# A change to a kernel

A Trainium2 kernel in Tile for eight cores. Each change is traced through the code before it is run; then its result is given, and at the end why.

## The inputs

From the reference program:

~~~python
D_MODEL = 1024
BATCH = 1
SEQ = 512
DEPTH = 1
N_HEADS = 8
HEAD_DIM = 64
ATTN_WIDTH = N_HEADS * HEAD_DIM
MOBA_BLOCK = 256
MOBA_TOPK = 3
MOBA_Q_CHUNK = 64
POOL_WINDOWS = (2, 4, 8, 16)
POOL_GROUPS = len(POOL_WINDOWS)
POOL_WIDTH = D_MODEL // 2
POOL_GROUP_WIDTH = POOL_WIDTH // POOL_GROUPS
N_BRANCHES = 2
IN_WIDTH = 3 * ATTN_WIDTH + POOL_WIDTH + N_BRANCHES * D_MODEL
REL_BUCKETS = 32
REL_MAX_DIST = 128
N_EXPERT_GROUPS = 4
EXPERTS_PER_GROUP = 8
N_EXPERTS = N_EXPERT_GROUPS * EXPERTS_PER_GROUP
EXPERT_TOPK = 2
D_EXPERT = D_MODEL // 2
N_MOD = 6
EPS = 1e-6
NEG_INF = -1e30
kernel_name = "hybrid_moba_pool_hmoe_adaln_block"
_drawn_inputs = setup_float32
def setup_float32(seed: int = 0) -> dict:
    key = jax.random.key(0)
    ks = jax.random.split(key, 22)
    f32 = jnp.float32
    D = D_MODEL
    PGW = POOL_GROUP_WIDTH
    def nrm(k, shape, s):
        return jax.random.normal(k, shape, f32) * s
    return {
        "x": nrm(ks[0], (BATCH, SEQ, D), 1.0),
        "c": nrm(ks[1], (BATCH, D), 1.0),
        "w_ada": nrm(ks[2], (DEPTH, D, N_MOD * D), 0.5 * D ** -0.5),
        "b_ada": nrm(ks[3], (DEPTH, N_MOD * D), 0.02),
        "norm1_g": 1.0 + nrm(ks[4], (DEPTH, D), 0.05),
        "w_in": nrm(ks[5], (DEPTH, D, IN_WIDTH), D ** -0.5),
        "b_gate": nrm(ks[6], (DEPTH, N_BRANCHES * D), 0.02),
        "rel_bias": nrm(ks[7], (REL_BUCKETS, N_HEADS), 0.5),
        "pool_w": nrm(ks[8], (DEPTH, POOL_GROUPS, PGW, PGW), PGW ** -0.5),
        "pool_scale": 1.0 + nrm(ks[9], (DEPTH, POOL_WIDTH), 0.1),
        "w_branch_attn": nrm(ks[10], (DEPTH, ATTN_WIDTH, D), ATTN_WIDTH ** -0.5),
        "w_branch_pool": nrm(ks[11], (DEPTH, POOL_WIDTH, D), POOL_WIDTH ** -0.5),
        "w_out": nrm(ks[12], (DEPTH, D, D), D ** -0.5),
        "norm2_g": 1.0 + nrm(ks[13], (DEPTH, D), 0.05),
        "w_router_group": nrm(ks[14], (DEPTH, D, N_EXPERT_GROUPS), D ** -0.5),
        "b_router_group": nrm(ks[15], (DEPTH, N_EXPERT_GROUPS), 0.01),
        "w_router_expert": nrm(ks[16], (DEPTH, D, N_EXPERTS), D ** -0.5),
        "b_router_expert": nrm(ks[17], (DEPTH, N_EXPERTS), 0.01),
        "w_expert_gate": nrm(ks[18], (DEPTH, N_EXPERTS, D, D_EXPERT), D ** -0.5),
        "w_expert_up": nrm(ks[19], (DEPTH, N_EXPERTS, D, D_EXPERT), D ** -0.5),
        "w_expert_down": nrm(ks[20], (DEPTH, N_EXPERTS, D_EXPERT, D), D_EXPERT ** -0.5),
        "norm_f_g": 1.0 + nrm(ks[21], (D,), 0.05),
    }
def setup_float32(seed=0):
    import zlib
    import numpy as np
    out = dict(_drawn_inputs(seed))
    spreads = {}
    factors = {'b_ada': 3.203,
     'norm1_g': 4.895,
     'b_gate': 8.0,
     'rel_bias': 4.289,
     'pool_scale': 3.345,
     'norm2_g': 3.212,
     'b_router_group': 26.183,
     'b_router_expert': 8.0}
    for name, (base, spread) in spreads.items():
        noise = np.random.default_rng([zlib.crc32(name.encode()), seed]).standard_normal(out[name].shape)
        drawn = base * np.exp(spread * noise) if base else spread * noise
        out[name] = jnp.asarray(drawn.astype(out[name].dtype))
    for name, factor in factors.items():
        out[name] = (out[name] * factor).astype(out[name].dtype)
    return out
def setup_inputs():
    return {k: jnp.asarray(v).astype(jnp.bfloat16) for k, v in setup_float32(0).items()}
~~~

## The kernel

This version passes the check below. Parts that the changes do not touch are left out, as marked.

~~~python
import math
import numpy as np
import concourse.bass as bass
from concourse import mybir
DT = mybir.dt
F32, BF, FH = DT.float32, DT.bfloat16, DT.float16
AF = mybir.ActivationFunctionType
ALU = mybir.AluOpType
AX = mybir.AxisListType
GRP = [list(range(8))]
C = 64
def input_shard_spec():
# ... lines 13 to 17 left out
    large = 16 + (np.log(nf / np.float32(16)) / np.float32(math.log(8.0)) * np.float32(16)).astype(np.int32)
    return np.where(n < 16, n, np.minimum(large, 31))
def _consts():
    c = {}
    oh = np.zeros((32, 512), np.float32)
    m = np.arange(512)
    oh[_bucket(511 - m), m] = 1.0
    c["onehot"] = oh
    rc = np.zeros((8, 512), np.float32)
    cw = np.zeros((8, 4), np.float32)
    for r in range(8):
        w = (2, 4, 8, 16)[r // 2]
        rc[r] = 1.0 / np.minimum(np.arange(512) + 1, w)
        cw[r, 0:3] = [w >= 4, w >= 8, w >= 16]
    c["rc"], c["cw"] = rc, cw
    return c
def kernel(tc, ins, outs):
    nc = tc.nc
    out = outs[0]
    V, A, G, PE, SP = nc.vector, nc.scalar, nc.gpsimd, nc.tensor, nc.sync
    pid = nc.partition_id()
    npb = DT.np(BF) if hasattr(DT, "np") else None
    import ml_dtypes
    cs = _consts()
    dr = {"onehot": nc.inline_tensor(cs["onehot"].astype(ml_dtypes.bfloat16), name="c_onehot")}
    for k in ("rc", "cw"):
        dr[k] = nc.inline_tensor(cs[k], name="c_" + k)
    rsc = nc.dram_tensor("rsc", [640], BF)
    from contextlib import ExitStack
    st = ExitStack()
    with st:
# ... lines 49 to 57 stand in the diff
        wp = st.enter_context(tc.sbuf_pool(name="wp", bufs=1))
        early = e1.enter_context(tc.sbuf_pool(name="early", bufs=1))
        ident = ct([128, 128], BF, "ident")
        ones_ = ct([128, 128], BF, "onesb")
        onesb = ones_
        G.memset(onesb[:], 1.0)
        G.affine_select(ident[:], onesb[:], pattern=[[-1, 128]], compare_op=ALU.is_equal, fill=0.0, base=0, channel_multiplier=1)
        flip = early.tile([128, 128], BF, name="flip")
        G.affine_select(flip[:], onesb[:], pattern=[[1, 128]], compare_op=ALU.is_equal, fill=0.0, base=-127, channel_multiplier=1)
        tri = ct([128, 128], BF, "tri")
        G.affine_select(tri[:], onesb[:], pattern=[[1, 128]], compare_op=ALU.is_gt, fill=0.0, base=0, channel_multiplier=-1)
        iota = ct([128, C], F32, "iota")
        G.iota(iota[:], pattern=[[1, C]], base=0, channel_multiplier=0, allow_small_or_imprecise_dtypes=True)
        SYNC = mybir.DependencyInfo(mybir.DependencyClass.Sync, mybir.DependencyReason.DATA)
        chain = []
        def after(inst, on):
            tc.add_manual_dep(inst.ins, on.ins.name, SYNC, reason="load order")
        def big(dst, src):
            i = SP.dma_start(out=dst, in_=src)
            chain.append(i)
# ... lines 78 to 98 stand in the diff
        A.dma_start(out=onehot[:], in_=dr["onehot"][:, :])
# ... lines 100 to 116 stand in the diff
        G.memset(pwb[:], 0.0)
        for g in range(4):
            SP.dma_start(out=pwb[32 * g:32 * g + 32, :, 128 * g:128 * g + 128],
                         in_=ins["pool_w"][0, g].rearrange("(q t) n -> q t n", t=4))
# ... lines 121 to 128 stand in the diff
        SP.dma_start(out=wr[:, :, 4:36], in_=ins["w_router_expert"][0].rearrange("(k p) n -> p k n", p=128))
        SP.dma_start(out=brow[:, 0:4], in_=ins["b_router_group"][0:1, :].broadcast_to([64, 4]))
        SP.dma_start(out=brow[:, 4:36], in_=ins["b_router_expert"][0:1, :].broadcast_to([64, 32]))
        wo = wp.tile([128, 8, 1024], BF, name="wo")
        wov = ins["w_out"][0].rearrange("(k q) n -> q k n", q=128)
        for h in range(4):
            big(wo[:, 2 * h:2 * h + 2], wov[:, 2 * h:2 * h + 2])
        EW = {}
        def load_expert(e, pool):
            g = pool.tile([128, 8, 512], BF, name="eg%d" % e)
            u = pool.tile([128, 8, 512], BF, name="eu%d" % e)
            d = pool.tile([128, 4, 1024], BF, name="ed%d" % e)
            halves(g, ins["w_expert_gate"][0, e].rearrange("(k p) n -> p k n", p=128), 8)
            halves(u, ins["w_expert_up"][0, e].rearrange("(k p) n -> p k n", p=128), 8)
            halves(d, ins["w_expert_down"][0, e].rearrange("(k p) n -> p k n", p=128), 4)
            EW[e] = (g, u, d)
        for e in range(3):
            load_expert(e, xpool)
        sel = ct([128, 16], BF, "sel")
        with nc.allow_low_precision("0/1 values"):
            V.tensor_reduce(sel[:], ident[:].rearrange("p (a j) -> p j a", j=16), axis=AX.X, op=ALU.add)
        identf = ct([128, 128], F32, "identf")
# ... lines 151 to 192 stand in the diff
        V.reciprocal(rs[:], rs[:])
        xT = early.tile([128, 8, 512], BF, name="xT")
        for kk in range(4):
            tp = ps(BF)
            for h in range(2):
# ... lines 198 to 207 stand in the diff
            V.tensor_scalar(dg[:], identf[:], rs[:, t:t + 1], None, op0=ALU.mult)
            PE.matmul(rb[:, t * 128:t * 128 + 128], lhsT=onesf[:], rhs=dg[:], start=True, stop=True)
        rbc = early.tile([128, 512], F32, name="rbc")
# ... lines 211 to 216 stand in the diff
        V.memset(rrow[:], -1e30)
        V.tensor_copy(rrow[:, 0:512], rp[0:1, 0:512])
        A.dma_start(out=rsc[:].rearrange("(a b) -> a b", a=1), in_=rrow[:])
        tb = early.tile([128, 512], BF, name="tb")
        A.dma_start(out=tb[:], in_=bass.AP(rsc, 0, [[1, 128], [1, 512]]))
        V.tensor_scalar(wqk[:, :, 0, :], wqk[:, :, 0, :], 0.125, None, op0=ALU.mult)
        wh = early.tile([128, 8, 512], FH, name="wh", tag="xw")
# ... lines 224 to 232 stand in the diff
        bp = ps()
        for b in range(4):
            for k in range(8):
                w = wqk[:, k].rearrange("p a b -> p (a b)")[:, 128 * b:128 * b + 128] if b < 2 else wz[:, k, 128 * b - 256:128 * b - 128]
                PE.matmul(bp[:, 2 * b:2 * b + 2], lhsT=w, rhs=sh[:, k, :], start=(k == 0), stop=(k == 7))
        bc = early.tile([128, 4], F32, name="bc")
        V.tensor_reduce(bc[:], bp[:, 0:8].rearrange("p (n t) -> p n t", t=2), axis=AX.X, op=ALU.add)
        V.tensor_tensor(bc[:, 2:4], bc[:, 2:4], vt[:, 84:86], op=ALU.add)
        V.tensor_scalar(bc[:, 2:4], bc[:, 2:4], 0.5, None, op0=ALU.mult)
        def proj(b, two):
            p = ps()
            n = 16 if two else 8
            i = 0
            for k in range(8):
                for w in ((wh, wl) if two else (wh,)):
                    PE.matmul(p[:], lhsT=w[:, k, 128 * b:128 * b + 128], rhs=xT[:, k, :], start=(i == 0), stop=(i == n - 1))
                    i += 1
            t = early.tile([128, 512], F32, name="t%d" % b, tag="t", bufs=2)
            V.tensor_tensor(t[:], p[:], rbc[:], op=ALU.mult)
            return t
        t0 = proj(0, True)
        QS = early.tile([128, 512], FH, name="QS")
        KS = early.tile([128, 512], FH, name="KS")
        KL = early.tile([64, 512], FH, name="KL")
        A.activation(QS[0:64, :], t0[0:64, :], AF.Identity, bias=bc[0:64, 0:1])
        A.activation(KS[64:128, :], t0[64:128, :], AF.Identity, bias=bc[64:128, 0:1])
        V.scalar_tensor_tensor(QS[64:128, :], t0[0:64, :], bc[0:64, 0:1], QS[0:64, :], op0=ALU.add, op1=ALU.subtract)
        V.scalar_tensor_tensor(KL[:], t0[64:128, :], bc[64:128, 0:1], KS[64:128, :], op0=ALU.add, op1=ALU.subtract)
        G.tensor_copy(KS[0:64, :], KS[64:128, :])
# ... lines 262 to 270 stand in the diff
        vS = early.tile([128, 256], FH, name="vS")
        V.tensor_copy(vS[:], vp[:, 0:256])
# ... lines 273 to 279 stand in the diff
            PE.matmul(s[:, 0:n], lhsT=QS[0:64, qs], rhs=KL[:, 0:n], start=False, stop=True)
            mx = early.tile([128, 1], F32, name="mx%d" % i)
            V.tensor_reduce(mx[:], s[:, 0:n], axis=AX.X, op=ALU.max, negate=True)
            P = early.tile([128, 512], FH, name="P%d" % i, tag="P", bufs=2)
            P32 = early.tile([128, 512], F32, name="Pf%d" % i, tag="Pf", bufs=2)
            sm = early.tile([128, 1], F32, name="sm%d" % i)
            A.activation(P32[:, 0:n], s[:, 0:n], AF.Exp, bias=mx[:], accum_out=sm[:])
            V.reciprocal(sm[:], sm[:])
            V.tensor_scalar(P[:, 0:n], P32[:, 0:n], sm[:], None, op0=ALU.mult)
# ... lines 289 to 316 stand in the diff
            A.activation(gt[:, b - 2, :], t[:], AF.Tanh, scale=0.5, bias=bc[:, b:b + 1])
        gr = wp.tile([128, 16, 64], F32, name="gr")
        drx = wp.tile([128, 4, 64], F32, name="drx")
        orx = wp.tile([128, 4, 64], FH, name="orx")
        def a2a(dst, src, pat, **kw):
            with tc.collective(replica_groups=GRP, shared_outs=[dst], sems=1) as cc:
                inc = cc.remote_dma_broadcast_einops(dst, src, remote_sem=cc.sems[0], **{kw.pop("form", "rearrange"): pat}, **kw)
                cc.wait_inc(cc.sems[0], inc, acquire=[dst])
# ... lines 325 to 330 stand in the diff
        e1 = ExitStack()
        early = e1.enter_context(tc.sbuf_pool(name="mid", bufs=1, reuse_waits="tile"))
        modB = ct([128, 32], F32, "modB")
        V.tensor_tensor(modB[:], mB[:].rearrange("p r n -> p (r n)"), vt[:, 24:56], op=ALU.add)
# ... lines 335 to 340 stand in the diff
            hi = early.tile(list(src.shape), FH, name=name + "h")
            lo = early.tile(list(src.shape), FH, name=name + "l")
            s = 1.0 if scale is None else scale
            V.tensor_scalar(hi[:], src, s, None, op0=ALU.mult)
            V.scalar_tensor_tensor(lo[:], src, s, hi[:], op0=ALU.mult, op1=ALU.subtract)
            return hi, lo
        dh, dl = split(drx[:], "d")
        pp = ps()
        for g in range(4):
            i = 0
            for t in range(4):
                for d in (dh, dl):
                    PE.matmul(pp[:, 64 * g:64 * g + 64], lhsT=pwb[:, t, 128 * g:128 * g + 128], rhs=d[:, t, :], start=(i == 0), stop=(i == 7))
                    i += 1
        pl = early.tile([128, 4, 64], F32, name="pl")
        V.tensor_tensor(pl[:], pp[:, 0:256].rearrange("p (g c) -> p g c", g=4), vt[:, 80:84].unsqueeze(2).broadcast_to([128, 4, 64]), op=ALU.mult)
        plh, pll = split(pl[:], "pl")
        yp = ps()
        for m in range(8):
# ... lines 360 to 366 stand in the diff
        ya = ps()
        for m in range(8):
# ... lines 369 to 421 stand in the diff
        gs = early.tile([64, 1], F32, name="gs")
        A.activation(ge[:], z[:, 0:4], AF.Exp, bias=gm[:], accum_out=gs[:])
        pen = early.tile([64, 4], F32, name="pen")
        V.tensor_scalar(pen[:], z[:, 0:4], gm[:], 0.0, op0=ALU.add, op1=ALU.is_lt)
        V.tensor_scalar(pen[:], pen[:], -1e30, None, op0=ALU.mult)
        zm = early.tile([64, 4, 8], F32, name="zm")
        V.tensor_tensor(zm[:], z[:, 4:36].rearrange("p (g e) -> p g e", g=4), pen[:].unsqueeze(2).broadcast_to([64, 4, 8]), op=ALU.add)
        zmf = zm[:].rearrange("p g e -> p (g e)")
        m8 = early.tile([64, 8], F32, name="m8")
        V.max(m8[:], zmf)
        nm = early.tile([64, 1], F32, name="nm")
        V.tensor_scalar(nm[:], m8[:, 0:1], -1.0, None, op0=ALU.mult)
        ee = early.tile([64, 32], F32, name="ee")
        A.activation(ee[:], zmf, AF.Exp, bias=nm[:])
        den = early.tile([64, 1], F32, name="den")
        em = early.tile([64, 32], F32, name="em")
        V.scalar_tensor_tensor(em[:], zmf, m8[:, 1:2], ee[:], op0=ALU.is_ge, op1=ALU.mult, accum_out=den[:])
        V.tensor_tensor(den[:], den[:], gs[:], op=ALU.mult)
        V.reciprocal(den[:], den[:])
        cmb = early.tile([64, 32], F32, name="cmb")
# ... lines 442 to 447 stand in the diff
        V.tensor_scalar(mk[:], w4[:], 0.0, None, op0=ALU.is_gt)
        cp = ps()
        for t in range(4):
            for j in range(t + 1):
                PE.matmul(cp[:, 4 * t:4 * t + 4], lhsT=(tri if j == t else onesb)[:], rhs=mk[:, j, :], start=(j == 0), stop=(j == t))
        pos = ct([128, 16], F32, "pos")
        off = ct([128, 16], F32, "off")
        V.tensor_scalar(off[:], mk[:].rearrange("p t e -> p (t e)"), -4096.0, 4096.0, op0=ALU.mult, op1=ALU.add)
# ... lines 456 to 462 stand in the diff
            V.tensor_tensor(S[:, t], iota[:].unsqueeze(1).broadcast_to([128, 4, C]), pos[:, 4 * t:4 * t + 4].unsqueeze(2).broadcast_to([128, 4, C]), op=ALU.is_equal)
            V.tensor_tensor(SW[:, t], S[:, t], w4[:, t, :].unsqueeze(2).broadcast_to([128, 4, C]), op=ALU.mult)
        xg = lp.tile([128, 8, 256], BF, name="xg")
        for m2 in range(4):
            p = ps()
# ... lines 468 to 479 stand in the diff
            for t in range(4):
                PE.transpose(tp[:, 128 * t:128 * t + 128], SW[:, t, 2 * pr:2 * pr + 2, :].rearrange("p e c -> p (e c)"), ident[:])
            V.tensor_copy(ST[:, pr, :], tp[:, 0:512])
        yS = lp.tile([128, 2, 1024], BF, name="yS")
        for pr in range(2):
            acts = []
            for e in (2 * pr, 2 * pr + 1):
                pg, pu = ps(), ps()
                for wt, p in ((EW[e][0], pg), (EW[e][1], pu)):
                    for f in range(4):
                        for k in range(8):
                            PE.matmul(p[:, C * f:C * f + C], lhsT=wt[:, k, 128 * f:128 * f + 128], rhs=xg[:, k, C * e:C * e + C], start=(k == 0), stop=(k == 7))
                th = lp.tile([128, 4 * C], F32, name="th%d" % e, tag="th", bufs=2)
                A.activation(th[:], pg[:, 0:4 * C], AF.Tanh, scale=0.5)
                sg = lp.tile([128, 4 * C], F32, name="sg%d" % e, tag="sg", bufs=2)
                V.scalar_tensor_tensor(sg[:], th[:], 1.0, pg[:, 0:4 * C], op0=ALU.add, op1=ALU.mult)
                ac = lp.tile([128, 4, C], BF, name="ac%d" % e)
                V.scalar_tensor_tensor(ac[:].rearrange("p f c -> p (f c)"), sg[:], 0.5, pu[:, 0:4 * C], op0=ALU.mult, op1=ALU.mult)
                acts.append((e, ac))
            for h in range(2):
                p = ps()
                for e, ac in acts:
# ... lines 502 to 529 stand in the diff
        v3 = lp.tile([64, 1], F32, name="v3")
        V.tensor_scalar(v3[:], s3[0:64, 0:1], 1.0 / 1024, 1e-6, op0=ALU.mult, op1=ALU.add)
        r3 = lp.tile([64, 1], F32, name="r3")
        A.activation(r3[:], v3[:], AF.Sqrt)
        V.reciprocal(r3[:], r3[:])
        fp = ps(BF)
        for m in range(8):
            PE.transpose(fp[0:64, 128 * m:128 * m + 128], xf[:, m, :], ident[:])
        fo = lp.tile([64, 1024], BF, name="fo")
        V.tensor_scalar(fo[:, 0:512], fp[0:64, 0:512], r3[:], None, op0=ALU.mult)
        A.activation(fo[:, 512:1024], fp[0:64, 512:1024], AF.Copy, scale=r3[:])
        fa = lp.tile([128, 4, 1024], BF, name="fa", tag="yf")
        a2a(fa[:], fo[:], "R (p t) f -> S (R p) t f", form="repeat", sizes=dict(t=4))
        SP.dma_start(out=out[0].rearrange("(q t) f -> q t f", t=4), in_=fa[:])
~~~

## The check

Each version is built for the chip and then run in the instruction-level simulator with its race detector on. The run must end, and the outputs must be finite and agree with the reference within bounds. A version can fail by a data race, a semaphore race, a deadlock, NaN or inf, wrong values, a read of memory that it has not written, or a refusal by the build. The simulator fills memory that was never written with NaN and refuses most reads of bytes that still belong to an earlier tile. Tile gives a tile its slot at its first write; tiles of one tag take their slots in the order in which the code first writes them, while other ready work may be reordered; a deadlock over slots is found when the kernel is built.

## Change 1, to the kernel above

~~~diff
--- before.py
+++ after.py
@@ -49,9 +49,8 @@
         cpool = st.enter_context(tc.sbuf_pool(name="cpool", bufs=1))
         xpool = st.enter_context(tc.sbuf_pool(name="xpool", bufs=1))
         psp = st.enter_context(tc.psum_pool(name="psp", bufs=8))
-        def ps(dt=F32, n=512, p=128):
-            full = psp.tile([128, 512 if dt == F32 else 1024], dt, name="ps", tag="ps")
-            return full
+        def ps(dt=F32, tag="ps"):
+            return psp.tile([128, 512 if dt == F32 else 1024], dt, name=tag, tag=tag, bufs={"ps": 5, "s": 3}[tag])
         def ct(shape, dt, name, pool=None):
             return (pool or cpool).tile(shape, dt, name=name)
         e1 = ExitStack()
@@ -78,21 +77,47 @@
             if len(chain) > 3:
                 after(i, chain[-4])
             return i
+        crow = early.tile([8, 128], BF, name="crow")
+        SP.dma_start(out=crow[:], in_=ins["c"][0].rearrange("(a b) -> a b", b=128))
+        adaA = early.tile([128, 8, 256], BF, name="adaA", tag="ap")
+        big(adaA[:], ins["w_ada"][0, :, bass.ds(pid * 256, 256)].rearrange("(k p) n -> p k n", p=128))
+        x_sb = early.tile([128, 4, 1024], BF, name="x_sb", tag="xw")
+        xv = ins["x"][0].rearrange("(t p) f -> p t f", p=128)
+        for h in range(2):
+            big(x_sb[:, 2 * h:2 * h + 2], xv[:, 2 * h:2 * h + 2])
         rows = early.tile([128, 128], BF, name="rows")
         V.memset(rows[:], 0.0)
-        A.dma_start(out=rows[0:8, :], in_=ins["c"][0].rearrange("(a b) -> a b", b=128))
-        adaA = early.tile([128, 8, 256], BF, name="adaA", tag="ap")
-        big(adaA[:], ins["w_ada"][0, :, bass.ds(pid * 256, 256)].rearrange("(k p) n -> p k n", p=128))
         A.dma_start(out=rows[8:56, :], in_=ins["b_ada"][0].rearrange("(a b) -> a b", b=128))
         A.dma_start(out=rows[56:64, :], in_=ins["norm1_g"][0].rearrange("(a b) -> a b", b=128))
         A.dma_start(out=rows[64:72, :], in_=ins["norm2_g"][0].rearrange("(a b) -> a b", b=128))
         A.dma_start(out=rows[72:80, :], in_=ins["norm_f_g"].rearrange("(a b) -> a b", b=128))
         A.dma_start(out=rows[80:84, :], in_=ins["pool_scale"][0].rearrange("(a b) -> a b", b=128))
-        SP.dma_start(out=rows[84:86, :], in_=ins["b_gate"][0, bass.ds(pid * 256, 256)].rearrange("(a b) -> a b", b=128))
-        x_sb = early.tile([128, 4, 1024], BF, name="x_sb", tag="xw")
-        xv = ins["x"][0].rearrange("(t p) f -> p t f", p=128)
-        for h in range(2):
-            big(x_sb[:, 2 * h:2 * h + 2], xv[:, 2 * h:2 * h + 2])
+        A.dma_start(out=rows[84:86, :], in_=ins["b_gate"][0, bass.ds(pid * 256, 256)].rearrange("(a b) -> a b", b=128))
+        cp_ = ps(BF)
+        PE.transpose(cp_[:, 0:8], crow[:], ident[0:8, 0:8])
+        cc_ = early.tile([128, 8], F32, name="cc_")
+        V.tensor_copy(cc_[:], cp_[:, 0:8])
+        cth = early.tile([128, 8], F32, name="cth")
+        A.activation(cth[:], cc_[:], AF.Tanh, scale=0.5)
+        V.tensor_scalar(cth[:], cth[:], 0.5, 0.5, op0=ALU.mult, op1=ALU.add)
+        ca = early.tile([128, 8], F32, name="ca")
+        V.tensor_tensor(ca[:], cth[:], cc_[:], op=ALU.mult)
+        ch = early.tile([128, 8, 2], BF, name="ch")
+        V.tensor_copy(ch[:, :, 0], ca[:])
+        V.tensor_tensor(ch[:, :, 1], ca[:], ch[:, :, 0], op=ALU.subtract)
+        def ada(wt, n, name):
+            p = ps()
+            for j in range(n):
+                for k in range(8):
+                    PE.matmul(p[:, 2 * j:2 * j + 2], lhsT=wt[:, k, 128 * j:128 * j + 128], rhs=ch[:, k, :], start=(k == 0), stop=(k == 7))
+            m = early.tile([128, n], F32, name=name)
+            V.tensor_reduce(m[:], p[:, 0:2 * n].rearrange("p (n t) -> p n t", t=2), axis=AX.X, op=ALU.add)
+            g = ct([128, 8, n], F32, name + "g")
+            with tc.collective(replica_groups=GRP, shared_outs=[g[:]], sems=1) as cc:
+                inc = cc.remote_dma_broadcast_einops(g[:], m[:], remote_sem=cc.sems[0], repeat="R p f -> S p R f")
+                cc.wait_inc(cc.sems[0], inc, acquire=[g[:]])
+            return g, cc.last_trigger
+        mA, trigA = ada(adaA, 2, "mA")
         relb = early.tile([32, 1], BF, name="relb")
         SP.dma_start(out=relb[:], in_=ins["rel_bias"][:, bass.ds(pid, 1)])
         onehot = early.tile([32, 512], BF, name="onehot")
@@ -100,17 +125,20 @@
         wqk = early.tile([128, 8, 4, 64], BF, name="wqk")
         wv = ins["w_in"][0].rearrange("(k p) (w n) -> p k w n", p=128, w=8)
         for w in range(4):
-            SP.dma_start(out=wqk[:, :, w, :], in_=wv[:, :, w, bass.ds(pid * 64, 64)])
+            li = SP.dma_start(out=wqk[:, :, w, :], in_=wv[:, :, w, bass.ds(pid * 64, 64)])
+            if w == 0:
+                after(li, trigA)
         wz = early.tile([128, 8, 256], BF, name="wz")
         big(wz[:], ins["w_in"][0, :, 2048:4096][:, bass.ds(pid * 256, 256)].rearrange("(k p) n -> p k n", p=128))
         adaB = wp.tile([128, 8, 512], BF, name="adaB")
         av = ins["w_ada"][0, :, 2048:6144][:, bass.ds(pid * 512, 512)].rearrange("(k p) n -> p k n", p=128)
         for h in range(2):
             big(adaB[:, 4 * h:4 * h + 4], av[:, 4 * h:4 * h + 4])
-        rc = early.tile([128, 512], F32, name="rc")
-        A.dma_start(out=rc[64:128, :], in_=dr["rc"][bass.ds(pid, 1), :].broadcast_to([64, 512]))
+        rc = early.tile([128, 256], F32, name="rc")
+        A.dma_start(out=rc[64:128, :], in_=dr["rc"][bass.ds(pid, 1), 0:256].broadcast_to([64, 256]))
+        A.dma_start(out=rc[0:64, :], in_=dr["rc"][bass.ds(pid, 1), 256:512].broadcast_to([64, 256]))
         cw = early.tile([128, 4], F32, name="cw")
-        A.dma_start(out=cw[64:128, :], in_=dr["cw"][bass.ds(pid, 1), :].broadcast_to([64, 4]))
+        A.dma_start(out=cw[:], in_=dr["cw"][bass.ds(pid, 1), :].broadcast_to([128, 4]))
         wr = ct([128, 8, 36], BF, "wr")
         brow = ct([64, 36], BF, "brow")
         pwb = wp.tile([128, 4, 512], BF, name="pwb")
@@ -121,8 +149,9 @@
         def halves(dst, src, n):
             for h in range(2):
                 big(dst[:, n * h // 2:n * (h + 1) // 2], src[:, n * h // 2:n * (h + 1) // 2])
-        wbp = wp.tile([128, 4, 1024], BF, name="wbp", tag="wbp")
-        halves(wbp, ins["w_branch_pool"][0].rearrange("(g q) n -> q g n", q=128), 4)
+        wbp = [wp.tile([128, 2, 1024], BF, name="wbp%d" % h, tag="wbp%d" % h) for h in range(2)]
+        for h in range(2):
+            big(wbp[h][:], ins["w_branch_pool"][0].rearrange("(g q) n -> q g n", q=128)[:, 2 * h:2 * h + 2])
         wba = wp.tile([128, 4, 1024], BF, name="wba")
         halves(wba, ins["w_branch_attn"][0].rearrange("(q t) n -> q t n", t=4), 4)
         SP.dma_start(out=wr[:, :, 0:4], in_=ins["w_router_group"][0].rearrange("(k p) n -> p k n", p=128))
@@ -151,42 +180,20 @@
         V.tensor_copy(identf[:], ident[:])
         identh = ct([128, 128], FH, "identh")
         V.tensor_copy(identh[:], ident[:])
-        onesf = early.tile([128, 128], F32, name="onesf")
+        onesf = ct([128, 128], F32, "onesf")
         G.memset(onesf[:], 1.0)
         vtp = ps(BF)
         PE.transpose(vtp[:, 0:128], rows[:], ident[:])
         vt = ct([128, 128], F32, "vt")
         V.tensor_copy(vt[:], vtp[:, 0:128])
-        cth = early.tile([128, 8], F32, name="cth")
-        A.activation(cth[:], vt[:, 0:8], AF.Tanh, scale=0.5)
-        V.tensor_scalar(cth[:], cth[:], 0.5, 0.5, op0=ALU.mult, op1=ALU.add)
-        ca = early.tile([128, 8], F32, name="ca")
-        V.tensor_tensor(ca[:], cth[:], vt[:, 0:8], op=ALU.mult)
-        ch = early.tile([128, 8, 2], BF, name="ch")
-        V.tensor_copy(ch[:, :, 0], ca[:])
-        V.tensor_tensor(ch[:, :, 1], ca[:], ch[:, :, 0], op=ALU.subtract)
-        def ada(wt, n, name):
-            p = ps()
-            for j in range(n):
-                for k in range(8):
-                    PE.matmul(p[:, 2 * j:2 * j + 2], lhsT=wt[:, k, 128 * j:128 * j + 128], rhs=ch[:, k, :], start=(k == 0), stop=(k == 7))
-            m = early.tile([128, n], F32, name=name)
-            V.tensor_reduce(m[:], p[:, 0:2 * n].rearrange("p (n t) -> p n t", t=2), axis=AX.X, op=ALU.add)
-            g = ct([128, 8, n], F32, name + "g")
-            with tc.collective(replica_groups=GRP, shared_outs=[g[:]], sems=1) as cc:
-                inc = cc.remote_dma_broadcast_einops(g[:], m[:], remote_sem=cc.sems[0], repeat="R p f -> S p R f")
-                cc.wait_inc(cc.sems[0], inc, acquire=[g[:]])
-            return g
-        mA = ada(adaA, 2, "mA")
-        modA = ct([128, 16], F32, "modA")
-        V.tensor_tensor(modA[:], mA[:].rearrange("p r n -> p (r n)"), vt[:, 8:24], op=ALU.add)
-        a1 = ct([128, 8], F32, "a1")
-        V.scalar_tensor_tensor(a1[:], modA[:, 8:16], 1.0, vt[:, 56:64], op0=ALU.add, op1=ALU.mult)
-        mB = ada(adaB, 4, "mB")
         ss = early.tile([128, 4], F32, name="ss")
         sqj = early.tile([128, 1024], BF, name="sqj", tag="sw")
-        for t in range(4):
-            A.activation(sqj[:], x_sb[:, t, :], AF.Square, accum_out=ss[:, t:t + 1])
+        sqk = early.tile([128, 1024], BF, name="sqk", tag="t", bufs=2)
+        for t in range(4):
+            if t < 2:
+                A.activation(sqj[:], x_sb[:, t, :], AF.Square, accum_out=ss[:, t:t + 1])
+            else:
+                V.scalar_tensor_tensor(sqk[:], x_sb[:, t, :], 1.0, x_sb[:, t, :], op0=ALU.mult, op1=ALU.mult, accum_out=ss[:, t:t + 1])
         V.tensor_scalar(ss[:], ss[:], 1.0 / 1024, 1e-6, op0=ALU.mult, op1=ALU.add)
         rs = early.tile([128, 4], F32, name="rs")
         A.activation(rs[:], ss[:], AF.Sqrt)
@@ -198,10 +205,7 @@
                 for t in range(4):
                     PE.transpose(tp[:, h * 512 + t * 128:h * 512 + t * 128 + 128], x_sb[:, t, (2 * kk + h) * 128:(2 * kk + h) * 128 + 128], ident[:])
             dst = xT[:, 2 * kk:2 * kk + 2, :].rearrange("p a b -> p (a b)")
-            if kk % 2 == 0:
-                V.tensor_copy(dst, tp[:])
-            else:
-                A.copy(dst, tp[:])
+            V.tensor_copy(dst, tp[:])
         rb = ps()
         for t in range(4):
             dg = early.tile([128, 128], F32, name="dg%d" % t, tag="dg", bufs=2)
@@ -211,6 +215,10 @@
         A.copy(rbc[:], rb[:])
         xo = ct([128, 8, 64], F32, "xo")
         V.tensor_copy(xo[:], xT[:, :, bass.ds(pid * 64, 64)])
+        modA = ct([128, 16], F32, "modA")
+        V.tensor_tensor(modA[:], mA[:].rearrange("p r n -> p (r n)"), vt[:, 8:24], op=ALU.add)
+        a1 = ct([128, 8], F32, "a1")
+        V.scalar_tensor_tensor(a1[:], modA[:, 8:16], 1.0, vt[:, 56:64], op0=ALU.add, op1=ALU.mult)
         rp = ps()
         PE.matmul(rp[0:1, 0:512], lhsT=relb[:], rhs=onehot[:], start=True, stop=True)
         rrow = early.tile([1, 640], BF, name="rrow")
@@ -224,9 +232,10 @@
         wl = early.tile([128, 8, 256], FH, name="wl", tag="sw")
         for k in range(8):
             wk = wqk[:, k].rearrange("p a b -> p (a b)")
-            V.tensor_scalar(wh[:, k, 0:256], wk, a1[:, k:k + 1], None, op0=ALU.mult)
+            A.activation(wh[:, k, 0:256], wk, AF.Copy, scale=a1[:, k:k + 1])
             V.scalar_tensor_tensor(wl[:, k, :], wk, a1[:, k:k + 1], wh[:, k, 0:256], op0=ALU.mult, op1=ALU.subtract)
-            A.activation(wh[:, k, 256:512], wz[:, k, :], AF.Copy, scale=a1[:, k:k + 1])
+        for k in range(8):
+            G.tensor_scalar(wh[:, k, 256:512], wz[:, k, :], a1[:, k:k + 1], None, op0=ALU.mult)
         sh = early.tile([128, 8, 2], BF, name="sh")
         V.tensor_copy(sh[:, :, 0], modA[:, 0:8])
         V.tensor_tensor(sh[:, :, 1], modA[:, 0:8], sh[:, :, 0], op=ALU.subtract)
@@ -262,9 +271,10 @@
         t1 = proj(1, True)
         vT = early.tile([64, 512], FH, name="vT")
         A.activation(vT[:], t1[0:64, :], AF.Identity, bias=bc[0:64, 1:2])
-        U = early.tile([128, 528], F32, name="U")
+        U = early.tile([128, 272], F32, name="U")
         V.memset(U[64:128, 0:16], 0.0)
-        V.tensor_scalar(U[64:128, 16:528], t1[64:128, :], bc[64:128, 1:2], None, op0=ALU.add)
+        V.tensor_scalar(U[64:128, 16:272], t1[64:128, 0:256], bc[64:128, 1:2], None, op0=ALU.add)
+        A.activation(U[0:64, :], t1[64:128, 240:512], AF.Identity, bias=bc[64:128, 1:2])
         vp = ps(FH)
         for t in range(4):
             PE.transpose(vp[:, 64 * t:64 * t + 64], vT[:, 128 * t:128 * t + 128], identh[0:64, 0:64])
@@ -273,7 +283,7 @@
         PT = early.tile([128, 4, 512], FH, name="PT", tag="ap")
         for i in range(4):
             n = 128 * (i + 1)
-            s = ps()
+            s = ps(tag="s")
             qs = slice(128 * i, 128 * i + 128)
             PE.matmul(s[:, 0:n], lhsT=flip[:], rhs=tb[:, 512 - n:512], start=True, stop=False)
             PE.matmul(s[:, 0:n], lhsT=QS[:, qs], rhs=KS[:, 0:n], start=False, stop=False)
@@ -289,28 +299,24 @@
             tp = ps(FH)
             for k in range(i + 1):
                 PE.transpose(tp[:, 128 * k:128 * k + 128], P[:, 128 * k:128 * k + 128], identh[:])
-            dst = PT[:, 0:i + 1, qs]
-            src = tp[:, 0:n].rearrange("p (k q) -> p k q", q=128)
-            if i % 2 == 0:
-                V.tensor_copy(dst, src)
-            else:
-                A.copy(dst, src)
+            V.tensor_copy(PT[:, 0:i + 1, qs], tp[:, 0:n].rearrange("p (k q) -> p k q", q=128))
         op_ = ps()
         for k in range(4):
             PE.matmul(op_[0:64, 128 * k:512], lhsT=vS[:, 64 * k:64 * k + 64], rhs=PT[:, k, 128 * k:512], start=(k == 0), stop=(k == 3))
         oT = early.tile([64, 512], FH, name="oT")
         A.copy(oT[:], op_[0:64, :])
-        cur, pad = U, 16
+        cur = U
         for j, shf in enumerate((1, 2, 4, 8)):
-            nx = early.tile([128, 528], F32, name="pw%d" % j, tag="pw", bufs=2)
-            V.memset(nx[64:128, 0:16], 0.0)
-            sc = 1.0 if j == 0 else cw[64:128, j - 1:j]
-            V.scalar_tensor_tensor(nx[64:128, 16:528], cur[64:128, 16 - shf:528 - shf], sc, cur[64:128, 16:528], op0=ALU.mult, op1=ALU.add)
+            nx = early.tile([128, 272], F32, name="pw%d" % j, tag="pw", bufs=2)
+            lo = 2 * shf - 1
+            sc = 1.0 if j == 0 else cw[:, j - 1:j]
+            V.scalar_tensor_tensor(nx[:, lo:272], cur[:, lo - shf:272 - shf], sc, cur[:, lo:272], op0=ALU.mult, op1=ALU.add)
             cur = nx
-        dT = early.tile([128, 512], F32, name="dT")
-        V.tensor_tensor(dT[64:128, :], cur[64:128, 16:528], rc[64:128, :], op=ALU.mult)
+        dT = early.tile([128, 256], F32, name="dT")
+        V.tensor_tensor(dT[:], cur[:, 16:272], rc[:], op=ALU.mult)
         dm = early.tile([64, 512], F32, name="dm")
-        V.tensor_tensor(dm[:], dT[64:128, :], U[64:128, 16:528], op=ALU.subtract)
+        V.tensor_tensor(dm[:, 0:256], dT[64:128, :], U[64:128, 16:272], op=ALU.subtract)
+        V.tensor_tensor(dm[:, 256:512], dT[0:64, :], U[0:64, 16:272], op=ALU.subtract)
         gt = early.tile([128, 2, 512], F32, name="gt")
         for b in (2, 3):
             t = proj(b, False)
@@ -325,6 +331,7 @@
         a2a(drx[:], dm[:], "R (p t) (S c) -> S (R p) t c", sizes=dict(t=4))
         a2a(gr[:], gt[:], "R p t (S c) -> S p (R t) c")
         a2a(orx[:], oT[:], "R (p t) (S c) -> S (R p) t c", sizes=dict(t=4))
+        mB, _ = ada(adaB, 4, "mB")
         e1.close()
         x3pool = st.enter_context(tc.sbuf_pool(name="x3pool", bufs=1, reuse_waits="tile"))
         load_expert(3, x3pool)
@@ -335,6 +342,23 @@
         a2 = ct([128, 8], F32, "a2")
         V.scalar_tensor_tensor(a2[:], modB[:, 16:24], 1.0, vt[:, 64:72], op0=ALU.add, op1=ALU.mult)
         gate1, shift2, gate2 = modB[:, 0:8], modB[:, 8:16], modB[:, 24:32]
+        sb = ct([128, 8, 2], BF, "sb")
+        G.tensor_copy(sb[:, :, 0], shift2)
+        G.tensor_tensor(sb[:, :, 1], shift2, sb[:, :, 0], op=ALU.subtract)
+        bw = ps()
+        for m in range(8):
+            for j in range(2):
+                PE.matmul(bw[0:64, 0:36], lhsT=sb[:, m, j:j + 1].broadcast_to([128, 64]), rhs=wr[:, m, :], start=(m + j == 0), stop=(m + j == 8))
+        brow2 = ct([64, 36], F32, "brow2")
+        V.tensor_tensor(brow2[:], bw[0:64, 0:36], brow[:], op=ALU.add)
+        g2row = ct([128, 1024], F32, "g2row")
+        for h in range(2):
+            gp = ps()
+            for m in range(4):
+                dg = ct([128, 128], F32, "gdg%d" % (4 * h + m))
+                G.tensor_scalar(dg[:], identf[:], gate2[:, 4 * h + m:4 * h + m + 1], None, op0=ALU.mult)
+                PE.matmul(gp[:, 128 * m:128 * m + 128], lhsT=onesf[:], rhs=dg[:], start=True, stop=True)
+            A.copy(g2row[:, 512 * h:512 * h + 512], gp[:])
         def col(v):
             return v.unsqueeze(2).broadcast_to([128, 8, 64])
         def split(src, name, scale=None):
@@ -360,7 +384,7 @@
             i = 0
             for g in range(4):
                 for d in (plh, pll):
-                    PE.matmul(yp[:, 64 * m:64 * m + 64], lhsT=wbp[:, g, 128 * m:128 * m + 128], rhs=d[:, g, :], start=(i == 0), stop=(i == 7))
+                    PE.matmul(yp[:, 64 * m:64 * m + 64], lhsT=wbp[g // 2][:, g % 2, 128 * m:128 * m + 128], rhs=d[:, g, :], start=(i == 0), stop=(i == 7))
                     i += 1
         mp = early.tile([128, 8, 64], F32, name="mp")
         V.scalar_tensor_tensor(mp[:].rearrange("p a b -> p (a b)"), gr[:, 8:16, :].rearrange("p a b -> p (a b)"), 1.0, yp[:], op0=ALU.add, op1=ALU.mult)
@@ -369,53 +393,61 @@
             for t in range(4):
                 PE.matmul(ya[:, 64 * m:64 * m + 64], lhsT=wba[:, t, 128 * m:128 * m + 128], rhs=orx[:, t, :], start=(t == 0), stop=(t == 3))
         mi = early.tile([128, 512], F32, name="mi")
-        V.scalar_tensor_tensor(mi[:], gr[:, 0:8, :].rearrange("p a b -> p (a b)"), 1.0, ya[:], op0=ALU.add, op1=ALU.mult)
-        V.tensor_tensor(mi[:], mi[:], mp[:].rearrange("p a b -> p (a b)"), op=ALU.add)
-        mh, ml = split(mi[:], "mi", 0.5)
+        mh = early.tile([128, 512], FH, name="mh")
+        ml = early.tile([128, 512], FH, name="ml")
         xo1 = ps()
-        for m in range(8):
-            i = 0
-            for k in range(8):
-                for d in (mh, ml):
-                    PE.matmul(xo1[:, 64 * m:64 * m + 64], lhsT=wo[:, k, 128 * m:128 * m + 128], rhs=d[:, 64 * k:64 * k + 64], start=(i == 0), stop=(i == 15))
-                    i += 1
+        mpf, gaf = mp[:].rearrange("p a b -> p (a b)"), gr[:, 0:8, :].rearrange("p a b -> p (a b)")
+        first = True
+        for h in range(2):
+            hs = slice(256 * h, 256 * h + 256)
+            V.scalar_tensor_tensor(mi[:, hs], gaf[:, hs], 1.0, ya[:, hs], op0=ALU.add, op1=ALU.mult)
+            V.tensor_tensor(mi[:, hs], mi[:, hs], mpf[:, hs], op=ALU.add)
+            A.activation(mh[:, hs], mi[:, hs], AF.Copy, scale=0.5)
+            V.scalar_tensor_tensor(ml[:, hs], mi[:, hs], 0.5, mh[:, hs], op0=ALU.mult, op1=ALU.subtract)
+            for m in range(8):
+                for k in range(4 * h, 4 * h + 4):
+                    for d in (mh, ml):
+                        last = h == 1 and m == 7 and k == 7 and d is ml
+                        PE.matmul(xo1[:, 64 * m:64 * m + 64], lhsT=wo[:, k, 128 * m:128 * m + 128], rhs=d[:, 64 * k:64 * k + 64], start=first, stop=last, skip_group_check=True)
+                        first = False
         x1 = ct([128, 8, 64], F32, "x1")
-        V.tensor_tensor(x1[:], xo1[:].rearrange("p (m c) -> p m c", m=8), col(gate1), op=ALU.mult)
-        V.tensor_tensor(x1[:], x1[:], xo[:], op=ALU.add)
         sq = early.tile([128, 8, 64], BF, name="sq")
-        A.activation(sq[:], x1[:], AF.Square)
-        x1a = early.tile([128, 8, 64], F32, name="x1a")
-        V.tensor_tensor(x1a[:], x1[:], col(a2[:]), op=ALU.mult)
+        xh_ = early.tile([128, 8, 64], BF, name="xh_")
+        xl_ = early.tile([128, 8, 64], BF, name="xl_")
+        xaf = early.tile([128, 8, 64], F32, name="xaf")
+        x1v = xo1[:].rearrange("p (m c) -> p m c", m=8)
+        for h in range(2):
+            ms = slice(4 * h, 4 * h + 4)
+            b = [128, 4, 64]
+            V.tensor_tensor(x1[:, ms], x1v[:, ms], gate1[:, ms].unsqueeze(2).broadcast_to(b), op=ALU.mult)
+            V.tensor_tensor(x1[:, ms], x1[:, ms], xo[:, ms], op=ALU.add)
+            A.activation(sq[:, ms], x1[:, ms], AF.Square)
+            V.tensor_tensor(xh_[:, ms], x1[:, ms], a2[:, ms].unsqueeze(2).broadcast_to(b), op=ALU.mult)
+            G.tensor_tensor(xaf[:, ms], x1[:, ms], a2[:, ms].unsqueeze(2).broadcast_to(b), op=ALU.mult)
         s2 = ps()
         for m in range(8):
-            PE.matmul(s2[:, 0:64], lhsT=onesb[:], rhs=sq[:, m, :], start=(m == 0), stop=(m == 7))
-        v2 = early.tile([128, 64], F32, name="v2")
-        V.tensor_scalar(v2[:], s2[:, 0:64], 1.0 / 1024, 1e-6, op0=ALU.mult, op1=ALU.add)
-        r2 = early.tile([128, 64], F32, name="r2")
-        A.activation(r2[:], v2[:], AF.Sqrt)
+            PE.matmul(s2[0:64, 0:1], lhsT=sq[:, m, :], rhs=onesb[:, 0:1], start=(m == 0), stop=(m == 7))
+        r2 = early.tile([64, 1], F32, name="r2")
+        V.tensor_scalar(r2[:], s2[0:64, 0:1], 1.0 / 1024, 1e-6, op0=ALU.mult, op1=ALU.add)
+        A.activation(r2[:], r2[:], AF.Sqrt)
         V.reciprocal(r2[:], r2[:])
-        h2 = early.tile([128, 8, 64], F32, name="h2")
-        V.tensor_tensor(h2[:], x1a[:], r2[:].unsqueeze(1).broadcast_to([128, 8, 64]), op=ALU.mult)
-        V.tensor_tensor(h2[:], h2[:], col(shift2), op=ALU.add)
-        hh = early.tile([128, 8, 64], BF, name="hh")
-        hl = early.tile([128, 8, 64], BF, name="hl")
-        A.copy(hh[:], h2[:])
-        V.tensor_tensor(hl[:], h2[:], hh[:], op=ALU.subtract)
         htp = ps(BF)
         for m in range(8):
-            PE.transpose(htp[0:64, 128 * m:128 * m + 128], hh[:, m, :], ident[:])
-        hrow = early.tile([64, 1024], BF, name="hrow")
-        A.copy(hrow[:], htp[0:64, :])
-        h2r = wp.tile([128, 4, 1024], BF, name="h2r", tag="wbp")
-        a2a(h2r[:], hrow[:], "R (p t) f -> S (R p) t f", form="repeat", sizes=dict(t=4))
+            PE.transpose(htp[0:64, 128 * m:128 * m + 128], xh_[:, m, :], ident[:])
+        h2r = [wp.tile([128, 4, 512], BF, name="h2r%d" % h, tag="wbp%d" % h) for h in range(2)]
+        hrow = [early.tile([64, 512], BF, name="hrow%d" % h) for h in range(2)]
+        V.tensor_scalar(hrow[0][:], htp[0:64, 0:512], r2[:], None, op0=ALU.mult)
+        A.activation(hrow[1][:], htp[0:64, 512:1024], AF.Copy, scale=r2[:])
+        a2a(h2r[0][:], hrow[0][:], "R (p t) f -> S (R p) t f", form="repeat", sizes=dict(t=4))
+        V.tensor_tensor(xl_[:], xaf[:], xh_[:], op=ALU.subtract)
         lg = ps()
         i = 0
-        for m in range(8):
-            for d in (hh, hl):
+        for d in (xh_, xl_):
+            for m in range(8):
                 PE.matmul(lg[0:64, 0:36], lhsT=d[:, m, :], rhs=wr[:, m, :], start=(i == 0), stop=(i == 15))
                 i += 1
         z = early.tile([64, 36], F32, name="z")
-        V.tensor_tensor(z[:], lg[0:64, 0:36], brow[:], op=ALU.add)
+        V.scalar_tensor_tensor(z[:], lg[0:64, 0:36], r2[:], brow2[:], op0=ALU.mult, op1=ALU.add)
         gm = early.tile([64, 1], F32, name="gm")
         V.tensor_reduce(gm[:], z[:, 0:4], axis=AX.X, op=ALU.max, negate=True)
         ge = early.tile([64, 4], F32, name="ge")
@@ -442,6 +474,11 @@
         V.tensor_scalar(cmb[:], em[:], den[:], None, op0=ALU.mult)
         cr = ct([128, 4, 32], F32, "cr")
         a2a(cr[:], cmb[:], "R (p t) f -> S (R p) t f", form="repeat", sizes=dict(t=4))
+        a2a(h2r[1][:], hrow[1][:], "R (p t) f -> S (R p) t f", form="repeat", sizes=dict(t=4))
+        x1h = ct([128, 8, 64], BF, "x1h")
+        x1l = ct([128, 8, 64], BF, "x1l")
+        G.tensor_copy(x1h[:], x1[:])
+        G.tensor_tensor(x1l[:], x1[:], x1h[:], op=ALU.subtract)
         w4 = ct([128, 4, 4], F32, "w4")
         V.tensor_copy(w4[:], cr[:, :, bass.ds(pid * 4, 4)])
         mk = ct([128, 4, 4], BF, "mk")
@@ -456,7 +493,7 @@
         V.tensor_tensor(pos[:], cp[:, 0:16], off[:], op=ALU.add)
         e1.close()
         lp = st.enter_context(tc.sbuf_pool(name="late", bufs=1, reuse_waits="tile"))
-        ydn = lp.tile([128, 4, 1024], BF, name="ydn", tag="yf")
+        ydn = [lp.tile([128, 2, 1024], BF, name="ydn%d" % i) for i in range(2)]
         S = lp.tile([128, 4, 4, C], BF, name="S")
         SW = lp.tile([128, 4, 4, C], BF, name="SW")
         for t in range(4):
@@ -468,12 +505,9 @@
             for h in range(2):
                 m = 2 * m2 + h
                 for t in range(4):
-                    PE.matmul(p[:, 256 * h:256 * h + 256], lhsT=h2r[:, t, 128 * m:128 * m + 128], rhs=S[:, t].rearrange("p e c -> p (e c)"), start=(t == 0), stop=(t == 3))
-            dst = xg[:, 2 * m2:2 * m2 + 2, :].rearrange("p a b -> p (a b)")
-            if m2 % 2 == 0:
-                V.tensor_copy(dst, p[:])
-            else:
-                A.copy(dst, p[:])
+                    PE.matmul(p[:, 256 * h:256 * h + 256], lhsT=h2r[m // 4][:, t, 128 * (m % 4):128 * (m % 4) + 128], rhs=S[:, t].rearrange("p e c -> p (e c)"), start=(t == 0), stop=(t == 3))
+            V.tensor_scalar(xg[:, 2 * m2, :], p[:, 0:256], shift2[:, 2 * m2:2 * m2 + 1], None, op0=ALU.add)
+            A.activation(xg[:, 2 * m2 + 1, :], p[:, 256:512], AF.Identity, bias=shift2[:, 2 * m2 + 1:2 * m2 + 2])
         ST = lp.tile([128, 2, 512], BF, name="ST")
         for pr in range(2):
             tp = ps(BF)
@@ -502,28 +536,27 @@
                     lo = C * (e % 2)
                     for f in range(4):
                         PE.matmul(p[lo:lo + C, :], lhsT=ac[:, f, :], rhs=EW[e][2][:, f, 512 * h:512 * h + 512], start=(f == 0), stop=(f == 3))
-                (V.tensor_copy if h == 0 else A.copy)(yS[:, pr, 512 * h:512 * h + 512], p[:])
+                V.tensor_tensor(yS[:, pr, 512 * h:512 * h + 512], p[:], g2row[:, 512 * h:512 * h + 512], op=ALU.mult)
+        yr = [lp.tile([128, 2, 1024], BF, name="yr%d" % i) for i in range(2)]
+        yp2 = ps(tag="s")
+        ypv = yp2[:].rearrange("p (m t c) -> p m t c", m=8, t=4)
+        for j, d in enumerate((x1h, x1l)):
+            PE.matmul(ypv, lhsT=ident[:], rhs=d[:].rearrange("p m (c t) -> p m t c", t=4), start=(j == 0), stop=False, skip_group_check=True)
         for t in range(4):
             for h in range(2):
                 p = ps()
                 for pr in range(2):
                     PE.matmul(p[:], lhsT=ST[:, pr, 128 * t:128 * t + 128], rhs=yS[:, pr, 512 * h:512 * h + 512], start=(pr == 0), stop=(pr == 1))
-                (V.tensor_copy if h == 0 else A.copy)(ydn[:, t, 512 * h:512 * h + 512], p[:])
-        yr = lp.tile([128, 4, 1024], BF, name="yr")
-        a2a(yr[:], ydn[:], "R (S p) t f -> S (R p) t f")
-        yp2 = ps()
-        ypv = yp2[:].rearrange("p (m t c) -> p m t c", m=8, t=4)
-        for m in range(8):
-            for t in range(4):
-                PE.matmul(ypv[:, m, t, :], lhsT=yr[:, t, 128 * m:128 * m + 128], rhs=sel[:], start=True, stop=True)
-        x2 = lp.tile([128, 8, 64], F32, name="x2")
-        x2v = x2[:].rearrange("p m (c t) -> p m t c", t=4)
-        for m in range(8):
-            V.scalar_tensor_tensor(x2v[:, m], ypv[:, m], gate2[:, m:m + 1], x1[:, m].rearrange("p (c t) -> p t c", t=4), op0=ALU.mult, op1=ALU.add)
+                (V.tensor_copy if h == 0 else A.copy)(ydn[t // 2][:, t % 2, 512 * h:512 * h + 512], p[:])
+            if t % 2:
+                a2a(yr[t // 2][:], ydn[t // 2][:], "R (S p) t f -> S (R p) t f")
+        for t in range(4):
+            for m in range(8):
+                PE.matmul(ypv[:, m, t, :], lhsT=yr[t // 2][:, t % 2, 128 * m:128 * m + 128], rhs=sel[:], start=False, stop=(t == 3 and m == 7), skip_group_check=True)
         sq2 = lp.tile([128, 8, 64], BF, name="sq2")
-        A.activation(sq2[:], x2[:], AF.Square)
+        A.activation(sq2[:].rearrange("p m (c t) -> p m t c", t=4), ypv, AF.Square)
         xf = lp.tile([128, 8, 64], BF, name="xf")
-        V.tensor_tensor(xf[:], x2[:], col(vt[:, 72:80]), op=ALU.mult)
+        V.tensor_tensor(xf[:].rearrange("p m (c t) -> p m t c", t=4), ypv, vt[:, 72:80].unsqueeze(2).unsqueeze(3).broadcast_to([128, 8, 4, 16]), op=ALU.mult)
         s3 = ps()
         for m in range(8):
             PE.matmul(s3[0:64, 0:1], lhsT=sq2[:, m, :], rhs=onesb[:, 0:1], start=(m == 0), stop=(m == 7))
~~~

### Trace

1. Hunks in order.
- `ps()`: one tag with 8 banks becomes tags `ps` (5) and `s` (3).
- `crow`, `ada` and `mA` move early; `rows[84:86]` moves to the ACT queue.
- The first `wqk` load waits for `trigA`.
- `rc`, `U`, `pw`, `dT` fold 512 tokens onto two partition halves; `cw` fills 128 partitions.
- `wbp` and `h2r` are split in two, tags `wbp0`/`wbp1`.
- `onesf` moves to `cpool`; `sqk` joins tag `t`.
- `wh` is built on ACT and Pool; `s` takes tag `s`; `mB` moves behind the three exchanges.
- New in `cpool`: `sb`, `brow2`, `g2row`, eight `gdg`, `x1h`, `x1l`.
- `xo1` accumulates in two halves under one start; the norm and router are refactored around `r2`.
- `ydn` and `yr` are split; `ydn` drops tag `yf`; `x2` goes; `yp2` accumulates x1 and y.

2. PSUM slots: 5 + 3 = 8 banks of 2 KiB, `[128, 512]` F32 or `[128, 1024]` 2-byte. Can tag `ps` deadlock at 5? In the expert loop `pg`, `pu` and a down-projection `p` are live, with the next pair behind them, and each is freed by its ACT or Vector reader. `ya` and `xo1` overlap, which is two. `yp2` stays live across the `p` tiles, but on tag `s`, after the four score tiles. No cycle appears.

3. Early conditioning: `SP.dma_start(out=crow[:]...)` fills [8,128]; `PE.transpose(cp_[:, 0:8], crow[:], ident[0:8, 0:8])` gives [128,8], an even 2-byte count. `rows[0:8]` now holds the memset zeros; is `vt[:, 0:8]` read? The remaining reads are 8:24, 24:56, 56:64, 64:72, 72:80, 80:84 and 84:86, so no. The load behind `trigA` waits on `adaA` and `crow`, both issued earlier on SP, so that wait has no cycle through SP's own queue.

4. Pool windows. `U[64:128, 0:16]` is zero and 16:272 holds tokens 0..255; `U[0:64, :]` holds tokens 240..511. `lo = 2 * shf - 1`: shift 1 writes 1:272 and reads 0:271; shift 2 writes 3:272 and reads from 1; shift 4 writes 7:272 and reads from 3; shift 8 writes 15:272 and reads from 7. Each read starts at the column that the previous pass first wrote. `cur[:, 16:272]` is therefore written, and 15 halo tokens suffice for window 16. `rc[0:64]` has counts 256:512 and `cw` covers all partitions. `dm` joins the halves in the right order. Both inputs of each new `dm` instruction start in one quadrant. Closed.

5. `sqk` is 1024 × 2 = 2048 bytes, equal to a `t` tile, and is first written before `t0`. Its accumulator fills columns 2 and 3 of `ss`, ACT's fills 0 and 1. All four are written before `ss` is read.

6. `xo1`: `start=first` is true only for h=0, m=0, k=0, `mh`. The Trainium skill's PSUM page says a start clears the bits of the whole bank in the written quadrants, and later writes overwrite clear bits and add on set ones. M=128 covers all quadrants, so the first write of m=1..7 overwrites and every later one adds. Each m receives 4 × 2 matmuls per half, 16 in all. TensorE writes land in issue order. `yp2` uses the same idiom: the identity matmul with `x1h` spans all 512 columns with start, then `x1l` and the 32 `sel` matmuls add.

7. Router: `bw` has start at m+j=0 and stop at m+j=8, each met once. `z = lg * r2 + brow2` equals the old logits, with shift2 through `sb`'s high and low parts. `sb` is made from SBUF operands on Pool, so no PSUM reaches Pool. `lhsT` repeats one column 64 times.

8. Expert input: `xg` adds `shift2` after the gather. Empty slots become `shift2` instead of 0; does that leak? `SW` is `S` times the weight, so an empty slot's row of `ST` is zero. `g2row[p, 128m+j]` sums ones against diag(gate2[:, m]), hence gate2 of feature 128m+j, matching the columns of `yS`. Closed.

9. Exchange buffers: `h2r[h]` takes the slot of `wbp[h]`, 4 × 512 × 2 = 4096 bytes against 2 × 1024 × 2 = 4096. The last readers of `wbp` are the `yp` matmuls, before either exchange. `ydn[0]` is complete at t=1, `ydn[1]` at t=3, where `if t % 2` sends them.

10. Space, since `cpool` and `late` both grew, in bytes per partition with 32-byte padding.
- `cpool`: ident, onesb, tri, iota 1024; wr 576; brow 96; sel 32; identf 512; identh 256; onesf 512; vt 512; `mAg` 64; `mBg` 128; xo 2048; modA 64; a1 32; modB 128; a2 32; sb 32; brow2 160; g2row 4096; eight gdg 4096; x1 2048; x1h and x1l 2048; cr 512; w4, mk, pos, off 224. Total 19232.
- `xpool`: 3 × 24576 = 73728.
- `wp`: adaB 8192, pwb 4096, wbp 8192, wba 8192, wo 16384, gr 4096, drx 1024, orx 512 = 50688.
- These three live to the end: 143648.

11. First phase: `early` sums to about 67904 (xT 8192, `xw` 8192, `ap`, `sw`, `t`, wqk, wz, Pf and gt 4096 each, the rest smaller). 143648 + 67904 = 211552. The Trainium skill's SBUF page gives 224 KiB active less 16 KiB scratch, about 208 KiB, or 212992. This phase fits by roughly 1,300.

12. Last phase: `x3pool` is entered on `st` and stays, 24576. `late`: ydn 8192, S and SW 4096, xg 4096, ST 2048, yS 4096, th 2048, sg 2048, four ac 2048, yr 8192, sq2 and xf 2048, v3 and r3 64, fo 2048, fa 8192 = 49216. `fa` still says `tag="yf"`, but `ydn` no longer has that tag, so its 8192 bytes are shared with nothing. 143648 + 24576 + 49216 = 217440, which is 4448 above 212992.

13. Does the same method fit the earlier version? There `cpool` is 19232 − 10944 = 8288 and `late` is 43072 with `yf` shared and `x2` present: 132704 + 24576 + 43072 = 200352, which fits. Could a tag close the gap? The eight `gdg%d` names are eight tags, and `ydn0/1`, `yr0/1`, `fa` are five; with bufs=1 each has its own slot, and none of the five pools closes before the end.

14. No fault of order, bits or values was found; the riskiest such access, the single-start `xo1`, closes in step 6. The space total is what remains: the last phase asks for about 212.3 KiB where about 208 are usable. If the allocator's limit is as stated, the build refuses the kernel on every schedule, before any simulation. The doubt is that the margin is only 4448 bytes and the limit is given as approximate.

Verdict before the run: the build refuses it (chance of passing: 36 in 100).

### Result

The version was refused by the build.

~~~text
ValueError: Not enough space for pool "late" with 48.0625 kb per partition, max_allocated=0 in MemoryType.SB. There was 43.5625 kb per partition left
Pool allocated at kernel.py:558
~~~

## Trying a fix

Step 12 found this: its 49216 bytes for `late` are the message's 48.0625 kb, against 43.5625 kb left, a 4608-byte gap. A repair must restore the `yf` sharing that `fa` lost; keeping `ydn` as one tile in that tag saves 8192 bytes, while both sends stay split.

~~~diff
--- before.py
+++ after.py
@@ -494,5 +494,5 @@
         e1.close()
         lp = st.enter_context(tc.sbuf_pool(name="late", bufs=1, reuse_waits="tile"))
-        ydn = [lp.tile([128, 2, 1024], BF, name="ydn%d" % i) for i in range(2)]
+        ydn = lp.tile([128, 4, 1024], BF, name="ydn", tag="yf")
         S = lp.tile([128, 4, 4, C], BF, name="S")
         SW = lp.tile([128, 4, 4, C], BF, name="SW")
@@ -548,7 +548,7 @@
                 for pr in range(2):
                     PE.matmul(p[:], lhsT=ST[:, pr, 128 * t:128 * t + 128], rhs=yS[:, pr, 512 * h:512 * h + 512], start=(pr == 0), stop=(pr == 1))
-                (V.tensor_copy if h == 0 else A.copy)(ydn[t // 2][:, t % 2, 512 * h:512 * h + 512], p[:])
+                (V.tensor_copy if h == 0 else A.copy)(ydn[:, t, 512 * h:512 * h + 512], p[:])
             if t % 2:
-                a2a(yr[t // 2][:], ydn[t // 2][:], "R (S p) t f -> S (R p) t f")
+                a2a(yr[t // 2][:], ydn[:, t - 1:t + 1], "R (S p) t f -> S (R p) t f")
         for t in range(4):
             for m in range(8):
~~~

`late` falls to 41024 bytes against 44608 left, so it fits by 3584. The first send reads `ydn[:, 0:2]` while rows 2 and 3 are written, which are disjoint bytes. `fa` takes the slot only after both sends have read it, as one send had to before the change. The remaining risk is a fault in the rest of the large change that the refusal hid, such as the accumulation in `xo1` or `yp2`. Chance of passing: 81 in 100.

The patched version passed the check.

The build now accepts the kernel and the simulated run passes; the patched version was not run on a chip. This cures the fault for the check: `late` really asks for less. It gives up the two `ydn` tiles and the slot that `fa` had to itself, but both sends stay split. The sentence that a repair must restore the `yf` sharing was too strict: a one-tile `yr` sharing its slot with `fa` would free the same 8192 bytes, and that was not run. No run tested a hunk alone.

## Why change 1 failed

The rule comes from the code and the message: without `offset=`, tiles of one pool share bytes only by tag, and a pool must fit in what the other open pools leave. Before the change, `ydn` and `fa` shared one slot under `tag="yf"`, and `cpool`, open to the end, was 10944 bytes smaller. It took both: with those 10944 bytes back, 55552 would be left for the 49216 of `late`, and with the shared slot back `late` fits at 41024.

On a chip. The build refuses this version, so no program exists and nothing reaches a chip.

The trace in hindsight. The forecast was right, by the real cause. Step 12 decided it: its total for `late` is the message's figure to the byte, and it names the orphaned `tag="yf"`. The excess of 4448 bytes in steps 12 and 14 is 160 below the reported one. The printed tiles give 168224 for the other pools, so the 160 bytes lie outside them, in space that the listing does not show or in the limit that step 11 took as 212992; the message does not say which. The doubt of step 14 over the approximate limit is settled by the refusal. The order and value claims of steps 2 to 9 could not be run in the refused version; the patched version keeps almost all of that code and passed, so no second fault was hidden from the check.

To carry over. When a tile that shares a slot by tag is split or renamed, look for the other tile still carrying the old tag, and sum the bytes of the late pool together with every pool still open, including constants added to them.
